# A change to a kernel

A Trainium2 kernel in Tile. Each change is traced through the code before it is run; then its result is given, and at the end why.

## The inputs

From the reference program:

~~~python
D_MODEL = 1024
BATCH = 1
SEQ = 1024
DEPTH = 2
GRID_W = 64
CTX_LEN = 256
CHUNK = 128
WINDOW = 128
HEAD_DIM = 64
N_GROUPS = 4
GROUP_WIDTH = D_MODEL // N_GROUPS
MIX_WIDTH = N_GROUPS * GROUP_WIDTH
N_HEADS = GROUP_WIDTH // HEAD_DIM
N_KV_HEADS = N_HEADS // 2
KV_WIDTH = N_KV_HEADS * HEAD_DIM
IN_SPLITS = (2 * GROUP_WIDTH, GROUP_WIDTH,
             GROUP_WIDTH, GROUP_WIDTH, GROUP_WIDTH, GROUP_WIDTH,
             GROUP_WIDTH, KV_WIDTH, KV_WIDTH, GROUP_WIDTH,
             GROUP_WIDTH, KV_WIDTH, KV_WIDTH, GROUP_WIDTH)
IN_WIDTH = 11 * GROUP_WIDTH + 4 * KV_WIDTH
ROPE_BASE = 10000.0
RMS_EPS = 1e-6
ATTN_SCALE = HEAD_DIM ** -0.5
NEG_INF = -1e30
kernel_name = 'hybrid_parallel_group_flow_block'
_drawn_inputs = setup_inputs
def setup_inputs(seed: int = 0) -> dict:
    key = jax.random.key(seed)
    ks = jax.random.split(key, 20)
    f32 = jnp.float32
    nrm = lambda k, shape, s: jax.random.normal(k, shape, f32) * s
    base_rate = jnp.asarray(np.log(-np.log(1.0 - 2.0 ** (-5.0 - np.arange(N_HEADS)))), f32)
    return {
        'x': nrm(ks[0], (BATCH, SEQ, D_MODEL), 1.0),
        'c': nrm(ks[1], (BATCH, D_MODEL), 1.0),
        'ctx': nrm(ks[2], (BATCH, CTX_LEN, D_MODEL), 1.0),
        'c_ctx': nrm(ks[3], (D_MODEL,), 1.0),
        'norm_gain': 1.0 + nrm(ks[4], (DEPTH, D_MODEL), 0.02),
        'w_mod': nrm(ks[5], (DEPTH, D_MODEL, 3 * D_MODEL), 0.5 * D_MODEL ** -0.5),
        'b_mod': nrm(ks[6], (DEPTH, 3 * D_MODEL), 0.01),
        'w_in': nrm(ks[7], (DEPTH, D_MODEL, IN_WIDTH), D_MODEL ** -0.5),
        'w_out': nrm(ks[8], (DEPTH, MIX_WIDTH, D_MODEL), MIX_WIDTH ** -0.5),
        'mlp_mix': nrm(ks[9], (DEPTH, N_HEADS, CHUNK, CHUNK), CHUNK ** -0.5),
        'mlp_bias': 1.0 + nrm(ks[10], (DEPTH, N_HEADS, CHUNK), 0.1),
        'ret_decay_fwd': base_rate + nrm(ks[11], (DEPTH, N_HEADS), 0.05),
        'ret_decay_bwd': base_rate + nrm(ks[12], (DEPTH, N_HEADS), 0.05),
        'ret_norm': 1.0 + nrm(ks[13], (DEPTH, N_HEADS, HEAD_DIM), 0.02),
        'attn_q_norm': 1.0 + nrm(ks[14], (DEPTH, HEAD_DIM), 0.02),
        'attn_k_norm': 1.0 + nrm(ks[15], (DEPTH, HEAD_DIM), 0.02),
        'swa_q_norm': 1.0 + nrm(ks[16], (DEPTH, HEAD_DIM), 0.02),
        'swa_k_norm': 1.0 + nrm(ks[17], (DEPTH, HEAD_DIM), 0.02),
        'swa_sink': nrm(ks[18], (DEPTH, N_HEADS), 0.5),
    }
def setup_inputs(seed=0):
    import zlib
    import numpy as np
    out = dict(_drawn_inputs(seed))
    spreads = {}
    factors = {'norm_gain': 8.0,
     'b_mod': 5.959,
     'mlp_bias': 5.8,
     'ret_norm': 52.703,
     'attn_q_norm': 8.0,
     'attn_k_norm': 8.0,
     'swa_q_norm': 8.0,
     'swa_k_norm': 8.0,
     'swa_sink': 8.0}
    for name, (base, spread) in spreads.items():
        noise = np.random.default_rng([zlib.crc32(name.encode()), seed]).standard_normal(out[name].shape)
        drawn = base * np.exp(spread * noise) if base else spread * noise
        out[name] = jnp.asarray(drawn.astype(out[name].dtype))
    for name, factor in factors.items():
        out[name] = (out[name] * factor).astype(out[name].dtype)
    return out
~~~

## The kernel

This version passes the check below. Parts that the changes do not touch are left out, as marked.

~~~python
import heapq
from collections import deque
import numpy as np
import concourse.bacc as bacc
import concourse.bass as bass
import concourse.tile as tile
from concourse import mybir
from concourse.bass_utils import run_bass_kernel_spmd
F32 = mybir.dt.float32
F32R = mybir.dt.float32r
BF16 = mybir.dt.bfloat16
F16 = mybir.dt.float16
AF = mybir.ActivationFunctionType
ALU = mybir.AluOpType
AX = mybir.AxisListType
DEPTH = 2
NL = 8
NT = 10
KT = 8
GROUPS = ["C0", "gg", "C1", "sg", "D0", "D1", "v", "ua0", "Ba0", "Bb0", "Ba1", "Bb1", "ua1"]
BLOCKS = {"A0": 0, "B0": 1, "B1": 2, "C0": 3, "C1": 4, "D0": 5, "D1": 6, "A1": 7}
BLOCK_ORDER = [0, 2, 3, 4, 5, 6, 7, 1]
NG = len(GROUPS)
TERMS = ((0, 0), (0, 1), (1, 0))
CHUNKS = ((0, 4), (4, 4), (8, 2))
P_SCALE = 16384.0
QK_SCALE = 4096.0
GELU_C = 0.7978845608028654
AV_DELAY = 3
BUFS = {"ga": 5, "gv": 5, "gg": 2, "gd": 4, "sm": 8}
def _group_columns():
    r = np.arange
    cols = {"gg": r(2304, 2560), "sg": r(3072, 3328), "v": r(256, 512)}
    for p in range(2):
        a, b = r(128 * p, 128 * p + 128), r(64 * p, 64 * p + 64)
        cols[f"C{p}"] = np.concatenate([1792 + a, 2048 + b, 2176 + b])
        cols[f"D{p}"] = np.concatenate([2560 + a, 2816 + b, 2944 + b])
        cols[f"ua{p}"] = np.concatenate([a, 512 + a])
        cols[f"Ba{p}"] = np.concatenate([1024 + a, 1280 + a])
        cols[f"Bb{p}"] = np.concatenate([768 + a, 1536 + a])
    return cols
def _constants():
    f = np.float32
    p = np.arange(128)
    parts = {}
    parts["ident"] = np.eye(128, dtype=f)
    sel = np.zeros((128, 2), f)
    sel[[0, 32, 64, 96], 0] = 1.0
    sel[[1, 33, 65, 97], 1] = 1.0
    parts["sel"] = sel
    parts["colj"] = np.stack([127 - p, p], axis=1).astype(f)
    t = np.arange(1024)
    inv = (f(1.0) / (f(10000.0) ** (np.arange(0, 32, 2, dtype=f) / f(32)))).astype(f)
    ar = (t // 64).astype(f)[:, None] * inv[None, :]
    ac = (t % 64).astype(f)[:, None] * inv[None, :]
    ang = np.concatenate([ar, ar, ac, ac], axis=-1).astype(f)
    sign = np.where((np.arange(64) % 32) < 16, -1.0, 1.0)
    parts["cos"] = np.cos(ang.astype(np.float64)).astype(f).reshape(8, 128, 64).transpose(1, 0, 2).reshape(128, 512)
# ... lines 59 to 70 left out
    for k, a in parts.items():
        where[k] = (n, n + a.shape[1])
        n += a.shape[1]
    return np.concatenate(list(parts.values()), axis=1).astype(f), where
def build(nc, tc, A, dbg=None):
    from contextlib import ExitStack
    with ExitStack() as es, tc.manual_schedule():
        Program(nc, tc, A, es, dbg or {}).run()
class Program:
    def __init__(self, nc, tc, A, es, dbg):
        self.tc, self.A = tc, A
        self.V, self.S, self.G, self.T, self.SP = dbg.get("engines", (nc.vector, nc.scalar, nc.gpsimd, nc.tensor, nc.sync))
        pool = lambda n, **k: es.enter_context(tc.tile_pool(name=n, bufs=1, **k))
        self.cp, self.wp, self.gp = pool("const"), pool("w"), pool("gen")
        self.dp = pool("scratch", space=bass.MemoryType.DRAM)
        self.pp = pool("ps", space=bass.MemoryType.PSUM)
        self.uid = 0
        self.n = self.seq = self.next = 0
        self.due, self.jobs = [], deque()
        self.lc = [None] * DEPTH
        self.mods = [{} for _ in range(DEPTH)]
        self.ready = [-1] * NT
        self.groups = []
        self.mixed_at = 0
        for l in range(DEPTH):
            self.groups += [A["win"][l, i] for i in range(NG)] + [A["wout"][l, i] for i in range(4)]
        self.gi = -1
        self.wt = {}
        self.raws = {}
    def nm(self, s):
        self.uid += 1
        return f"{s}_{self.uid}"
    def tile(self, pool, shape, dt, tag, n, bufs=1):
        return pool.tile(list(shape), dt, tag=tag, name=self.nm(n), bufs=bufs)
    def ga(self, shape=(128, 512), dt=F32, n="ga"):
        return self.tile(self.gp, shape, dt, "ga", n, BUFS["ga"])
    def gv(self, shape=(128, 512), dt=F32, n="gv"):
        return self.tile(self.gp, shape, dt, "gv", n, BUFS["gv"])
    def gg(self, shape=(128, 512), dt=F32, n="gg"):
        return self.tile(self.gp, shape, dt, "gg", n, BUFS["gg"])
    def gd(self, shape=(128, 512), dt=F32, n="gd"):
        return self.tile(self.gp, shape, dt, "gd", n, BUFS["gd"])
    def sm(self, e, n="sm"):
        return self.tile(self.gp, (128, 16), F32, "sm" + e, n, BUFS["sm"])
    def pj(self, n="pj"):
        return self.tile(self.pp, (128, 512), F32, "pj", n, 2)
    def pm(self, n="pm"):
        return self.tile(self.pp, (128, 512), F32, "pm", n, 3)
    def later(self, d, fn):
        self.seq += 1
        heapq.heappush(self.due, (self.n + d, self.seq, fn))
    def hook(self):
        self.n += 1
        while self.due and self.due[0][0] <= self.n:
            heapq.heappop(self.due)[2]()
        if self.jobs and self.n >= self.next:
            fn, gap = self.jobs.popleft()
            fn()
            self.next = self.n + gap
    def drain(self):
        while self.due or self.jobs:
            self.hook()
    def load_raw(self, g, q):
        if g < len(self.groups):
            r = self.raws[g, q] = self.tile(self.wp, (128, 512), F32, "raw", "raw", 4)
            self.SP.dma_start(out=r, in_=self.groups[g][:, 2 * q:2 * q + 2, :].rearrange("p a b -> p (a b)"))
    def split_w(self, g, q):
        if g < len(self.groups):
            rv = self.raws.pop((g, q)).rearrange("p (a b) -> p a b", a=2)
            w = self.tile(self.wp, (128, 2, 2, 256), F32R, "w", "w", 5)
            self.S.activation(w[:, :, 0, :], rv, AF.Copy)
            self.V.tensor_sub(w[:, :, 1, :], rv, w[:, :, 0, :].bitcast(F32))
            self.wt.setdefault(g, []).append(w)
    def next_group(self, mod=None):
        self.gi += 1
        g = self.gi + 1
        self.later(1, lambda: self.load_raw(g, 0))
        self.later(3, lambda: self.split_w(g, 0))
        if mod is not None:
            box = {}
            self.later(5, lambda: self.mod_load(mod, box))
# ... lines 152 to 157 left out
    def tail(self):
        g = self.gi + 1
        return {2 * q: (lambda q=q: self.split_w(g, q)) for q in (1, 2, 3)}
    def unit_a(self, W, pair, last=False, layer=None):
        ps = self.pj("ua")
# ... lines 163 to 174 left out
    def unit_b(self, W, b, ch, last=False):
        t0, n = CHUNKS[ch]
        ps = self.pj("ub")
        tail = self.tail() if last else {}
        for k in range(KT):
            if k % (2 if n == 4 else 4) == 0:
                self.hook()
            if k in tail:
                tail[k]()
            for m, (sa, sb) in enumerate(TERMS):
                self.T.matmul(ps[:, :128 * n], W[k // 2][:, k % 2, sa, 128 * b:128 * b + 128], self.HT[:, t0:t0 + n, k, sb, :],
                              start=(k == 0 and m == 0), stop=(k == KT - 1 and m == 2))
        return ps
    def constants(self):
        A, V, S, SP, cp = self.A, self.V, self.S, self.SP, self.cp
        _, self.cw = _constants()
        cw = self.cw
        self.first, self.small = cw["cos"][0], cw["da"][0]
        cc = cp.tile([128, KT, 2], F32, name="cc")
        SP.dma_start(out=cc, in_=A["cc"])
        cst = self.cst = cp.tile([128, self.small], F32, name="cst")
        SP.dma_start(out=cst[:, :self.first], in_=A["consts"][:, :self.first])
        C = lambda k: cst[:, cw[k][0]:cw[k][1]]
        self.ident, self.sel, self.colj = C("ident"), C("sel"), C("colj")
        self.cos = C("cos").rearrange("p (t d) -> p t d", t=8)
        self.sin = C("sin").rearrange("p (t d) -> p t d", t=8)
        self.mask = cp.tile([128, 1024], BF16, name="mask")
        self.mhalf = cp.tile([128, 16], F32, name="mhalf")
        V.memset(self.mhalf, -0.5)
        cth = cp.tile([128, KT, 2], F32, name="cth")
        S.activation(cth, cc, AF.Tanh, scale=0.5)
        self.cond = cp.tile([128, KT, 32], F32, name="cond")
        V.memset(self.cond, 0.0)
        V.scalar_tensor_tensor(cth, cth, 1.0, cc, ALU.add, ALU.mult)
        V.tensor_scalar(self.cond[:, :, 0:2], cth, 0.5, None, ALU.mult)
        self.HT = cp.tile([128, NT, KT, 2, 128], F32R, name="HT")
        dp = self.dp
        self.x1 = dp.tile([NL, 128, 1024], F32, name="x1")
        self.mxd = [dp.tile([NT, 128, KT, 128], F32, name=f"mxd{l}") for l in range(DEPTH)]
        self.gated = [dp.tile([2, 1024], F32, name=f"gate{l}") for l in range(DEPTH)]
        self.sgd = [dp.tile([2, 2, 128, NT * 128], F32, name=f"silu{l}") for l in range(DEPTH)]
        self.svd = [dp.tile([2, 128, NT * 128], F32, name=f"svt{l}") for l in range(DEPTH)]
    def more_constants(self):
        cw, c = self.cw, self.A["consts"]
        self.SP.dma_start(out=self.cst[:, self.first:], in_=c[:, self.first:self.small])
        for i in range(2):
            mf = self.gd(n="mf")
            self.SP.dma_start(out=mf, in_=c[:, cw["mask"][0] + 512 * i:cw["mask"][0] + 512 * i + 512])
            self.V.tensor_copy(self.mask[:, 512 * i:512 * i + 512], mf)
    def mod_setup(self, l):
        m, cp = self.mods[l], self.cp
        m["gcol"] = self.tile(cp, (128, KT), F32, "gcol", "gcol")
        self.SP.dma_start(out=m["gcol"], in_=self.A["gaincol"][l])
        m["bcol"] = self.tile(cp, (128, 24), F32, "bcol", "bcol")
        self.SP.dma_start(out=m["bcol"], in_=self.A["bmodcol"][l])
        m["A"] = self.tile(cp, (128, KT, 2), F32, "modA", "modA")
        m["B"] = self.tile(cp, (128, KT, 2), F32, "modB", "modB")
    def mod_load(self, mod, box):
        l, n = mod
        box["raw"] = []
        for q in range(4):
            r = self.tile(self.wp, (128, 512), F32, "raw", "raw", 4)
            self.SP.dma_start(out=r.rearrange("p (a b) -> p a b", a=2), in_=self.A["wmod"][l][:, 2 * q:2 * q + 2, 256 * n:256 * n + 256])
            box["raw"].append(r)
    def mod_products(self, mod, raw, box):
        ps = box["ps"] = self.pm("mod")
        for h in range(2):
            for q in range(4):
                self.T.matmul(ps[32 * q:32 * q + 32, 0:256], self.cond[:, 2 * q + h, :], raw[q][:, 256 * h:256 * h + 256],
                              start=(h == 0), stop=(h == 1))
    def mod_evac(self, mod, box):
        box["ms"] = self.ga(n="ms")
        self.S.activation(box["ms"][:, 0:256], box["ps"][:, 0:256], AF.Copy)
    def mod_finish(self, mod, box):
        l, n = mod
        m, ms, V = self.mods[l], box["ms"], self.V
# ... lines 251 to 271 left out
    def mod_store(self, mod, box):
        l, n = mod
        if n >= 8:
            o = 256 * (n - 8)
            self.SP.dma_start(out=self.gated[l][:, o:o + 256], in_=box["go"][0:2, 0:256])
    def rstd(self, ss, n, inv):
        t, r = self.sm("g", "rt"), self.sm("g", "rr")
        self.G.tensor_scalar(t[:, :n], ss, inv, 1e-6, ALU.mult, ALU.add)
        self.G.tensor_tensor(r[:, :n], t[:, :n], self.mhalf[:, :n], ALU.pow)
        return r
    def evac(self, ps, n=512):
        o = self.ga(n="ev")
        self.S.activation(o[:, :n], ps[:, :n], AF.Copy)
        return o
    def turn(self, dst, src, n, name):
        for i in range(n):
            self.T.transpose(dst[:, 128 * i:128 * i + 128], src[:, 128 * i:128 * i + 128], self.ident)
    def norm_pair(self, l, pair, x, steps):
        V, S, G = self.V, self.S, self.G
# ... lines 291 to 299 left out
        def part(q):
            k0 = 2 * q
            pt = self.pm("pt")
            pv = pt.rearrange("p (k t j) -> p k t j", k=2, t=2)
            for k in range(2):
                for i in range(2):
                    self.T.transpose(pv[:, k, i, :], x[:, i, 128 * (k0 + k):128 * (k0 + k) + 128], self.ident)
            self.later(steps[1], lambda: shift(q, pt))
        def shift(q, pt):
            k0 = 2 * q
            hf = self.ga(n="hf")
            for k in range(2):
                S.activation(hf[:, 256 * k:256 * k + 256], pt[:, 256 * k:256 * k + 256], AF.Identity,
                             scale=m["A"][:, k0 + k, c:c + 1], bias=m["B"][:, k0 + k, c:c + 1])
            self.later(steps[2], lambda: split(q, hf))
        def split(q, hf):
            hv = hf.rearrange("p (k t j) -> p t k j", k=2, t=2)
            hi, lo = (self.HT[:, 2 * pair:2 * pair + 2, 2 * q:2 * q + 2, s, :] for s in range(2))
            V.tensor_copy(hi, hv)
            G.tensor_sub(lo, hv, hi.bitcast(F32))
            if q == 3:
                self.ready[2 * pair] = self.ready[2 * pair + 1] = l
        for q in range(4):
            self.later(steps[0] + q * steps[3], lambda q=q: part(q))
    def layer_consts(self, l):
        A, V, S, SP, cp = self.A, self.V, self.S, self.SP, self.cp
        lc = self.lc[l] = {}
        t = lambda shape, n, tag=None: self.tile(cp, shape, F32, tag or n, n)
        mr = self.gd(n="mixr")
        SP.dma_start(out=mr.rearrange("p (h j) -> p h j", h=4), in_=A["mix"][l].rearrange("h i j -> i h j"))
        mb, rn, lg, lq, cd, sk = t((128, 4), "mbias"), t((128, 2), "rn"), t((128, 8), "lg"), t((128, 4), "lq"), t((128, 4), "cd"), t((128, 8), "sink")
        for dst, src in ((mb, "mbias"), (rn, "rnorm"), (lg, "rdall"), (lq, "rdpair"), (cd, "rdfb")):
            SP.dma_start(out=dst, in_=A[src][l])
        SP.dma_start(out=sk[:, 0:4], in_=A["sink"][l:l + 1, :].to_broadcast([128, 4]))
        gains = {}
        for gi, typ in enumerate("CD"):
# ... lines 336 to 340 left out
        for typ in "CD":
# ... lines 342 to 354 left out
        mt = lc["mixT"] = t((128, 4, 128), "mixT")
# ... lines 356 to 359 left out
        S.activation(cd, cd, AF.Exp, scale=-128.0)
# ... lines 361 to 366 left out
        def mix():
            pt = self.pm("mixp")
            self.turn(pt, mr, 4, "mix")
            V.tensor_copy(mt.rearrange("p h j -> p (h j)"), pt)
        self.later(2, mix)
    def decay_tables(self, l):
        V, S, lc = self.V, self.S, self.lc[l]
        tab = self.gd(n="tab")
        self.SP.dma_start(out=tab, in_=self.A["consts"][:, self.cw["da"][0]:self.cw["da"][0] + 512])
        da, db, rf, rb = (tab[:, 128 * i:128 * i + 128] for i in range(4))
        dec = lc["dec"] = self.tile(self.ap, (128, 4, 128), F32, "vf", "dec", 1)
        qd = lc["qd"] = self.tile(self.ap, (128, 2, 2, 128), F32, "HL", "qd", 3)
# ... lines 379 to 387 left out
    def nchunks(self):
        return 2 if self.last else 3
    def branches(self, l):
        self.l, self.last = l, l == DEPTH - 1
        sts = [{}, {}]
        with self.tc.tile_pool(name=f"att{l}", bufs=1, reuse_waits="tile") as self.ap:
            for gi, g in enumerate(GROUPS):
# ... lines 395 to 399 left out
                W = self.next_group(mod)
# ... lines 401 to 422 left out
    def qkv_group(self, W, typ, p):
        V, S, G = self.V, self.S, self.G
        l, lc = self.l, None
        qk = self.tile(self.ap, (128, NT, 4, 128), F16, "qkt", "qkt", 2)
        vf = self.tile(self.ap, (128, NT, 64), F32, "vf", "vf", 1)
        vh = self.tile(self.ap, (128, NT, 128), F16, "vh", "vh", 2)
        inv = self.tile(self.ap, (128, 1), F32, f"inv{typ}{p}", "inv", 1)
        def first(pair, ps):
            raw = self.evac(ps).rearrange("p (t c) -> p t c", t=2)
            sq = self.ga((128, 2, 192), n="sq")
            S.activation(sq, raw[:, :, 0:192], AF.Square)
            S.activation(vf[:, 2 * pair:2 * pair + 2, :], raw[:, :, 192:256], AF.Copy)
            self.later(1, lambda: second(pair, raw, sq))
        def second(pair, raw, sq):
            ss = self.sm("v", "ss")
            V.reduce_sum(ss[:, 0:6].rearrange("p (t h) -> p t h", t=2), sq.rearrange("p t (h d) -> p t h d", d=64), axis=AX.X)
            r = self.rstd(ss[:, 0:6], 6, 1.0 / 64)
            self.later(1, lambda: third(pair, raw, r))
        def third(pair, raw, r):
            qn = self.gv((128, 2, 192), n="qn")
            V.tensor_mul(qn.rearrange("p t (h d) -> p t h d", d=64), raw[:, :, 0:192].rearrange("p t (h d) -> p t h d", d=64),
                         r[:, 0:6].rearrange("p (t h) -> p t h", t=2).unsqueeze(3).to_broadcast([128, 2, 3, 64]))
            qg = self.gg((128, 2, 192), n="qg")
            G.tensor_mul(qg, qn, self.lc[l]["gain"][typ].unsqueeze(1).to_broadcast([128, 2, 192]))
            if pair < 4:
                self.later(1, lambda: fourth(pair, qg))
            else:
                self.later(1, lambda: sixth(pair, qg))
        def table(a, pair):
            return a[:, 2 * pair:2 * pair + 2, :].unsqueeze(2).to_broadcast([128, 2, 3, 64])
        def fourth(pair, qg):
            sw = self.ga((128, 12, 2, 16), n="sw")
            qv = qg.rearrange("p t (a b f) -> p (t a) b f", b=2, f=16)
            for b in range(2):
                S.activation(sw[:, :, b, :], qv[:, :, 1 - b, :], AF.Copy)
            qr = self.gv((128, 2, 192), n="qr")
            V.tensor_mul(qr.rearrange("p t (h d) -> p t h d", d=64), qg.rearrange("p t (h d) -> p t h d", d=64), table(self.cos, pair))
            self.later(1, lambda: fifth(pair, sw, qr))
        def fifth(pair, sw, qr):
            rt = self.gg((128, 2, 192), n="rt")
            G.tensor_mul(rt.rearrange("p t (h d) -> p t h d", d=64), sw.rearrange("p (t h a) b f -> p t h (a b f)", t=2, h=3), table(self.sin, pair))
            V.tensor_add(qr, qr, rt)
            self.later(1, lambda: sixth(pair, qr))
        def sixth(pair, qr):
            st = self.ga((128, 2, 4, 128), F16, n="st")
            q4 = qr[:, :, 0:128].rearrange("p t (h d) -> p t h d", d=64)
            k4 = qr[:, :, 128:192].unsqueeze(2).to_broadcast([128, 2, 2, 64])
            kv = lambda b: st[:, :, b, :].rearrange("p t (u d) -> p t u d", u=2)
            S.activation(st[:, :, 0:2, 0:64], q4, AF.Copy)
            S.activation(kv(2), k4, AF.Copy)
            V.tensor_sub(st[:, :, 0:2, 64:128], q4, st[:, :, 0:2, 0:64])
            V.tensor_sub(kv(3), k4, kv(2))
            self.later(1, lambda: self.SP.dma_start_transpose(
                out=qk[:, 2 * pair:2 * pair + 2, :, :].rearrange("p t b j -> p (t b) j"), in_=st.rearrange("p t b j -> p (t b j)")))
        def largest():
            vm, va = self.sm("v", "vm"), self.sm("g", "va")
            V.tensor_reduce(vm[:, 0:1], vf.rearrange("p t d -> p (t d)"), axis=AX.X, op=ALU.max, apply_absolute_value=True)
            G.partition_all_reduce(va[:, 0:1], vm[:, 0:1], 128, bass.bass_isa.ReduceOp.max)
            self.later(1, lambda: split(va))
        def split(va):
            vs = self.sm("v", "vs")
            V.tensor_scalar(vs[:, 0:1], va[:, 0:1], 1.0 / P_SCALE, 1e-30, ALU.mult, ALU.max)
            V.reciprocal(vs[:, 1:2], vs[:, 0:1])
            V.tensor_scalar(inv, vs[:, 0:1], 0.5 / P_SCALE, None, ALU.mult)
            G.tensor_scalar(vh[:, :, 0:64], vf, vs[:, 1:2], 1.0, ALU.mult, ALU.mult)
            self.later(1, lambda: V.scalar_tensor_tensor(vh[:, :, 64:128], vf, vs[:, 1:2], vh[:, :, 0:64], ALU.mult, ALU.subtract))
        def queue():
            for ch in range(self.nchunks()):
                t0, n = CHUNKS[ch]
                box = {}
                for t in range(t0, t0 + n):
                    self.attend(typ, p, qk, vh, inv, t, t0, n, box)
        for pair in range(5):
            ps = self.unit_a(W, pair, last=pair == 4, layer=l)
# ... lines 497 to 499 left out
    def attend(self, typ, p, qk, vh, inv, t, t0, n, box):
        V, S, G, T, SP = self.V, self.S, self.G, self.T, self.SP
        l, mask = self.l, self.mask
        msk = None
        if t >= NL:
            keys = [8, 9]
        elif typ == "C":
            keys = list(range(NT))
        elif t == 0:
            keys, msk = [1, 0, 8, 9], mask[:, 512:1024]
        elif t == NL - 1:
            keys, msk = [8, 9, t - 1, t], mask[:, 0:512]
        else:
            keys, msk = [8, 9, t - 1, t, t + 1], mask[:, 0:640]
        nk = len(keys)
        w = 128 * nk
        halves = [keys] if nk <= 5 else [keys[:5], keys[5:]]
        def scores(h):
            sp = self.tile(self.pp, (128, 1536), F32, "S", "S", 1)
            i = 0
            while i < nk:
                m = 1
                while i + m < nk and keys[i + m] == keys[i] + m and (i + m) % 4:
                    m += 1
                for b in (2, 3):
                    T.matmul(sp[:, 128 * i:128 * (i + m)], qk[:, t, h, :], qk[:, keys[i]:keys[i] + m, b, :], start=(b == 2), stop=(b == 3))
                i += m
            self.later(1, lambda: exps(h, sp))
        def exps(h, sp):
            lc = self.lc[l]
            cx, cn = lc["c"][typ]
            mx, sv = self.sm("v", "mx"), self.sm("s", "sx")
            P = self.tile(self.ap, (128, 1280), F32, "P", "P", 1)
            src = sp
            if msk is None:
                V.reduce_max(mx[:, 0:1], sp[:, :w], axis=AX.X)
            else:
                V.tensor_tensor_reduce(out=P[:, :w], in0=sp[:, :w], in1=msk, scale=1.0, scalar=-3e38, op0=ALU.add, op1=ALU.max, accum_out=mx[:, 0:1])
                src = P
            if typ == "C":
                V.tensor_scalar(mx[:, 1:2], mx[:, 0:1], cn, None, ALU.mult)
            else:
                V.tensor_scalar(mx[:, 1:2], mx[:, 0:1], cn, lc["nsink"][:, 2 * p + h:2 * p + h + 1], ALU.mult, ALU.min)
            S.activation(P[:, :w], src[:, :w], AF.Exp, scale=cx, bias=mx[:, 1:2], accum_out=sv[:, 0:1])
            if typ == "D":
                S.activation(sv[:, 1:2], lc["sink"][:, 2 * p + h:2 * p + h + 1], AF.Exp, bias=mx[:, 1:2])
            self.later(1, lambda: parts(h, P, sv))
        def parts(h, P, sv):
            pt = self.tile(self.ap, (128, 2, 10, 128), F16, "PT", "PT", 3)
            rs = self.sm("v", "rs")
            if typ == "C":
                V.tensor_scalar(rs[:, 0:1], sv[:, 0:1], 1.0 / P_SCALE, None, ALU.mult)
            else:
                V.tensor_scalar(rs[:, 0:1], sv[:, 0:1], sv[:, 1:2], 1.0 / P_SCALE, ALU.add, ALU.mult)
            V.reciprocal(rs[:, 1:2], rs[:, 0:1])
            o = 0
            for i, ks in enumerate(halves):
                m = 128 * len(ks)
                HL = self.tile(self.ap, (128, 1280), F16, "HL", "HL", 3)
                G.tensor_scalar(HL[:, 0:m], P[:, o:o + m], rs[:, 1:2], 1.0, ALU.mult, ALU.mult)
                V.scalar_tensor_tensor(HL[:, m:2 * m], P[:, o:o + m], rs[:, 1:2], HL[:, 0:m], ALU.mult, ALU.subtract)
                SP.dma_start_transpose(out=pt[:, i, 0:2 * len(ks), :], in_=HL[:, 0:2 * m])
                o += m
            self.later(AV_DELAY, lambda: values(h, pt))
        def values(h, pt):
            O = self.pm("O")
            for hf, ks in enumerate(halves):
                for j, kt in enumerate(ks):
                    for pl in range(2):
                        T.matmul(O[:, 0:128], vh[:, kt, :], pt[:, hf, pl * len(ks) + j, :],
                                 start=(hf == 0 and j == 0 and pl == 0), stop=(hf == len(halves) - 1 and j == len(ks) - 1 and pl == 1))
            self.later(1, lambda: out(h, O))
        def out(h, O):
            i = t - t0
            if i == 0 and h == 0:
                box["M"] = self.gv(n="M")
            M = box["M"]
            tt = self.ga(n="ot")
            a, b = 64 * h, 64 - 64 * h
            S.activation(tt[a:a + 64, 0:128], O[b:b + 64, 0:128], AF.Copy)
            V.tensor_add(M[a:a + 64, 128 * i:128 * i + 128], O[a:a + 64, 0:128], tt[a:a + 64, 0:128])
            if i == n - 1 and h == 1:
                gt = self.gd(n="gt")
                SP.dma_start(out=gt[:, :128 * n], in_=self.sgd[l][0 if typ == "C" else 1, p, :, 128 * t0:128 * (t0 + n)])
                self.later(2, lambda: gate(M, gt))
        def gate(M, gt):
            V.scalar_tensor_tensor(M[:, :128 * n], M[:, :128 * n], inv, gt[:, :128 * n], ALU.mult, ALU.mult)
            self.later(1, lambda: self.store_mixed(BLOCKS[f"{typ}{p}"], t0, n, M))
        ga, gb = (2, 2) if nk > 5 else (1, 1)
        self.jobs.append((lambda: scores(0), ga))
        self.jobs.append((lambda: scores(1), gb))
    def store_mixed(self, blk, t0, n, src):
        dst = self.mxd[self.l][t0:t0 + n, :, blk, :].rearrange("t p j -> p t j")
        self.SP.dma_start(out=dst, in_=src[:, :128 * n].rearrange("p (t j) -> p t j", t=n))
    def silu2(self, ps, n, then):
        raw = self.evac(ps, n)
        th = self.ga(n="th")
        self.S.activation(th[:, :n], raw[:, :n], AF.Tanh, scale=0.5)
        def fin():
            o = self.gv(n="sl")
            self.V.scalar_tensor_tensor(o[:, :n], th[:, :n], 1.0, raw[:, :n], ALU.add, ALU.mult)
            then(o)
        self.later(1, fin)
    def gelu2(self, ps, n, then):
        raw = self.evac(ps, n)
        w = self.ga(n="gsq")
        self.S.activation(w[:, :n], raw[:, :n], AF.Square)
        def poly():
            self.V.tensor_scalar(w[:, :n], w[:, :n], 0.044715, 1.0, ALU.mult, ALU.add)
            self.V.tensor_mul(w[:, :n], w[:, :n], raw[:, :n])
            self.S.activation(w[:, :n], w[:, :n], AF.Tanh, scale=GELU_C)
            self.later(1, fin)
        def fin():
            o = self.gv(n="ge")
            self.V.scalar_tensor_tensor(o[:, :n], w[:, :n], 1.0, raw[:, :n], ALU.add, ALU.mult)
            then(o)
        self.later(1, poly)
    def gate_group(self, W, gi):
        for b in range(2):
            for ch in range(self.nchunks()):
                t0, n = CHUNKS[ch]
                def store(o, b=b, t0=t0, n=n):
                    self.later(1, lambda: self.SP.dma_start(out=self.sgd[self.l][gi, b, :, 128 * t0:128 * (t0 + n)], in_=o[:, :128 * n]))
                last = b == 1 and ch == self.nchunks() - 1
                self.silu2(self.unit_b(W, b, ch, last), 128 * n, store)
    def v_group(self, W):
        V, S, T = self.V, self.S, self.T
        lc = self.lc[self.l]
        npair = 4 if self.last else 5
        def mix(g, pair):
            mo = self.pm("mo")
            for h in range(4):
                for c in range(2):
                    T.matmul(mo[:, 256 * c + 64 * h:256 * c + 64 * h + 64], lc["mixT"][:, h, :],
                             g[:, 256 * c + 64 * h:256 * c + 64 * h + 64], start=True, stop=True)
            self.later(1, lambda: bias(mo, pair))
        def bias(mo, pair):
            sv = self.gv(n="sv")
            for c in range(2):
                V.scalar_tensor_tensor(sv[:, 256 * c:256 * c + 256].rearrange("p (h d) -> p h d", d=64),
                                       mo[:, 256 * c:256 * c + 256].rearrange("p (h d) -> p h d", d=64), 0.5,
                                       lc["mbias"].unsqueeze(2).to_broadcast([128, 4, 64]), ALU.mult, ALU.add)
            self.later(2, lambda: turn(sv, pair))
        def turn(sv, pair):
            pt = self.pm("svt")
            for b in range(2):
                for c in range(2):
                    T.transpose(pt[:, 256 * b + 128 * c:256 * b + 128 * c + 128], sv[:, 256 * c + 128 * b:256 * c + 128 * b + 128], self.ident)
            self.later(1, lambda: store(pt, pair))
        def store(pt, pair):
            so = self.evac(pt)
            self.later(1, lambda: [self.SP.dma_start(out=self.svd[self.l][b, :, 256 * pair:256 * pair + 256], in_=so[:, 256 * b:256 * b + 256])
                                   for b in range(2)])
# ... lines 653 to 655 left out
    def ua_group(self, W, p):
        V, G, l = self.V, self.G, self.l
        for ch in range(self.nchunks()):
# ... lines 659 to 661 left out
            def got_u(u, box=box):
                box["u"] = u
            def got_g(g, box=box, t0=t0, n=n, w=w):
                m = self.gv(n="mm")
                V.scalar_tensor_tensor(m[:, :w], box["u"][:, :w], 0.25, g[:, :w], ALU.mult, ALU.mult)
                sv = self.gd(n="svl")
                self.SP.dma_start(out=sv[:, :w], in_=self.svd[l][p, :, 128 * t0:128 * t0 + w])
                def fin():
                    G.tensor_mul(m[:, :w], m[:, :w], sv[:, :w])
                    if p == 0:
                        self.later(1, lambda: self.store_mixed(BLOCKS["A0"], t0, n, m))
                    else:
                        self.later(1, lambda: self.split_mixed(t0, n, BLOCKS["A1"], 1, m[:, :w].rearrange("p (t k j) -> p t k j", t=n, k=1)))
                self.later(2, fin)
            self.gelu2(self.unit_b(W, 0, ch), w, got_u)
            self.silu2(self.unit_b(W, 1, ch, ch == self.nchunks() - 1), w, got_g)
            if p == 1:
                for t in range(t0, t0 + n):
                    for part in ((0, 4), (4, 3)):
                        self.mixed_at = max(self.mixed_at, self.n) + 1
                        self.later(self.mixed_at - self.n, lambda t=t, part=part: self.load_mixed(t, *part))
    def ret_kv_group(self, W, p, st):
        V, S, T, lc = self.V, self.S, self.T, self.lc[self.l]
        kv = st["kv"] = self.tile(self.ap, (128, NT, 2, 64), F32, "P", "kv", 1)
        ss = st["S"] = self.tile(self.ap, (128, NT, 2, 64), F32, "PT", "st", 3)
        kvt = self.tile(self.ap, (128, 2, NT * 128), F32, "qkt", "kvt", 2)
        kT = st["kT"] = kvt[:, 0, :]
        vt = st["v"] = kvt[:, 1, :].rearrange("p (t j) -> p t j", t=NT)
        def turn(t0, n, w, vT):
            pk, pt = self.pm("ktp"), self.pm("vtp")
            self.turn(pk, kT[:, 128 * t0:128 * t0 + w], n, "k")
            self.turn(pt, vT, n, "v")
            self.later(1, lambda: scale(t0, n, w, pk, pt))
        def scale(t0, n, w, pk, pt):
            pkv = pk.rearrange("p (t h d) -> p t h d", h=2, d=64)
            kfs = []
            for h in range(2):
                kf = self.gv((128, 4, 2, 64), n="kf")
                for fb in range(2):
                    V.tensor_scalar(kf[:, :n, fb, :], pkv[:, :n, h, :], lc["kd"][:, fb, 2 * p + h:2 * p + h + 1], None, ALU.mult)
                kfs.append(kf)
            S.activation(vt[:, t0:t0 + n, :], pt[:, :w].rearrange("p (t j) -> p t j", t=n), AF.Copy)
            self.later(1, lambda: prods(t0, n, w, kfs))
        def prods(t0, n, w, kfs):
            po = self.pm("kvp")
            for h in range(2):
                for i in range(n):
                    T.matmul(po[:, 128 * i + 64 * h:128 * i + 64 * h + 64], kfs[h][:, i].rearrange("p f d -> p (f d)"),
                             vt[:, t0 + i, 64 * h:64 * h + 64], start=True, stop=True)
            self.later(1, lambda: keep(t0, n, w, po))
        fs, bs = [8, 9, 0, 1, 2, 3, 4, 5, 6, 7], [9, 8, 7, 6, 5, 4, 3, 2, 1, 0]
        def keep(t0, n, w, po):
            V.tensor_copy(kv[:, t0:t0 + n].rearrange("p t h d -> p (t h d)"), po[:, :w])
            if t0 == 8:
                V.memset(ss[0:64, 8], 0.0)
                V.memset(ss[64:128, 9], 0.0)
                scan(0, fs, range(2))
            elif t0 == 0:
                scan(0, fs, range(2, 6))
            else:
                scan(64, bs, range(0, 3))
                scan(0, fs, range(6, 9))
                self.later(1, lambda: scan(64, bs, range(3, 6)))
                self.later(2, lambda: scan(64, bs, range(6, 9)))
        def scan(lo, seq, steps):
            for s in steps:
                a, b = seq[s], seq[s + 1]
                for h in range(2):
                    V.scalar_tensor_tensor(ss[lo:lo + 64, b, h, :], ss[lo:lo + 64, a, h, :], lc["cd"][lo:lo + 64, 2 * p + h:2 * p + h + 1],
                                           kv[lo:lo + 64, a, h, :], ALU.mult, ALU.add)
        for ch in (2, 0, 1):
            t0, n = CHUNKS[ch]
            w = 128 * n
            ps = self.unit_b(W, 0, ch)
            S.activation(kT[:, 128 * t0:128 * t0 + w], ps[:, :w], AF.Copy, scale=0.125)
            ps = self.unit_b(W, 1, ch, ch == 1)
            vT = self.evac(ps, w)
            self.later(2, lambda t0=t0, n=n, w=w, vT=vT: turn(t0, n, w, vT))
    def ret_out_group(self, W, p, st):
        V, S, T, lc = self.V, self.S, self.T, self.lc[self.l]
        ss, kT, vt = st["S"], st["kT"], st["v"]
        def queries(ps, t0, n, w, box):
            qT = self.evac(ps, w)
            qs = []
            for h in range(2):
                q = self.tile(self.ap, (128, 512), F32, "HL", "qs", 3)
                for fb in range(2):
                    V.tensor_mul(q[64 * fb:64 * fb + 64, :w].rearrange("p (t j) -> p t j", t=n),
                                 qT[64 * h:64 * h + 64, :w].rearrange("p (t j) -> p t j", t=n),
                                 lc["qd"][64 * h:64 * h + 64, p, fb, :].unsqueeze(1).to_broadcast([64, n, 128]))
                qs.append(q)
            self.later(2, lambda: scores(qT, qs, t0, n, w, box))
        def scores(qT, qs, t0, n, w, box):
            pcs = []
            for h in range(2):
                pc = self.pm("sc")
                for i in range(n):
                    t = t0 + i
                    T.matmul(pc[:, 128 * i:128 * i + 128], kT[64 * h:64 * h + 64, 128 * t:128 * t + 128],
                             qT[64 * h:64 * h + 64, 128 * i:128 * i + 128], start=True, stop=True)
                pcs.append(pc)
            self.later(1, lambda: decay(pcs, qs, t0, n, w, box))
        def decay(pcs, qs, t0, n, w, box):
            sc = []
            for h in range(2):
                sb = self.tile(self.ap, (128, 512), F32, "vh", "sb", 2)
                V.tensor_mul(sb[:, :w].rearrange("p (t j) -> p t j", t=n), pcs[h][:, :w].rearrange("p (t j) -> p t j", t=n),
                             lc["dec"][:, 2 * p + h, :].unsqueeze(1).to_broadcast([128, n, 128]))
                sc.append(sb)
            self.later(2, lambda: outs(sc, qs, t0, n, w, box))
        def outs(sc, qs, t0, n, w, box):
            y = self.pm("y")
            for i in range(n):
                for h in range(2):
                    o = y[:, 128 * i + 64 * h:128 * i + 64 * h + 64]
                    T.matmul(o, sc[h][:, 128 * i:128 * i + 128], vt[:, t0 + i, 64 * h:64 * h + 64], start=True, stop=False)
                    T.matmul(o, qs[h][:, 128 * i:128 * i + 128], ss[:, t0 + i, h, :], start=False, stop=True)
            self.later(1, lambda: norm(y, t0, n, w, box))
        def norm(y, t0, n, w, box):
            yr = self.evac(y, w)
            sq = self.ga(n="ysq")
            S.activation(sq[:, :w], yr[:, :w], AF.Square)
            s8 = self.sm("v", "ys")
            V.reduce_sum(s8[:, :2 * n], sq[:, :w].rearrange("p (t d) -> p t d", d=64), axis=AX.X)
            r = self.rstd(s8[:, :2 * n], 2 * n, 1.0 / 64)
            self.later(2, lambda: scale(yr, r, t0, n, w, box))
        def scale(yr, r, t0, n, w, box):
            yv = yr[:, :w].rearrange("p (t d) -> p t d", d=64)
            V.tensor_mul(yv, yv, r[:, :2 * n].unsqueeze(2).to_broadcast([128, 2 * n, 64]))
            self.later(1, lambda: turn(yr, t0, n, w, box))
        def turn(yr, t0, n, w, box):
            yt = self.pm("yt")
            self.turn(yt, yr, n, "y")
            self.later(1, lambda: gate(yt, t0, n, w, box))
        def gate(yt, t0, n, w, box):
            m = self.gv(n="ym")
            V.scalar_tensor_tensor(m[:, :w], yt[:, :w], lc["rn"][:, p:p + 1], box["rg"][:, :w], ALU.mult, ALU.mult)
            self.later(1, lambda: self.store_mixed(BLOCKS[f"B{p}"], t0, n, m))
        for ch in range(self.nchunks()):
# ... lines 801 to 805 left out
            def got(o, box=box):
                box["rg"] = o
            self.silu2(ps, w, got)
    def split_mixed(self, t0, n, k0, nk, src):
        hi, lo = (self.HT[:, t0:t0 + n, k0:k0 + nk, s, :] for s in range(2))
        if nk == 1:
            hi, lo, src = (a.rearrange("p t k j -> p (t k) j") for a in (hi, lo, src))
        elif n == 1:
            hi, lo, src = (a.rearrange("p t k j -> p (t k) j") for a in (hi, lo, src))
        self.S.activation(hi, src, AF.Copy)
        self.V.tensor_sub(lo, src, hi.bitcast(F32))
    def load_mixed(self, t, k0, nk):
        mr = self.gd(n="mr")
        self.SP.dma_start(out=mr[:, :128 * nk], in_=self.mxd[self.l][t, :, k0:k0 + nk, :].rearrange("p k j -> p (k j)"))
        self.later(2, lambda: self.split_mixed(t, 1, k0, nk, mr[:, :128 * nk].rearrange("p (t k j) -> p t k j", t=1, k=nk)))
    def finish_branches(self):
        while self.jobs:
            self.hook()
    def project(self, l, x_in):
        V, G, SP, A, last = self.V, self.G, self.SP, self.A, self.last
        npair = 4 if last else 5
        with self.tc.tile_pool(name=f"res{l}", bufs=1, reuse_waits="tile") as rp:
            XR = [rp.tile([128, 2, 1024], F32, name=f"xr{l}_{i}") for i in range(npair)]
            gb = [rp.tile([128, 1024], F32, name=f"gb{l}_{c}") for c in range(1 if last else 2)]
            for c in range(len(gb)):
                SP.dma_start(out=gb[c], in_=self.gated[l][c:c + 1, :].to_broadcast([128, 1024]))
            for n in range(4):
                W = self.next_group()
# ... lines 834 to 858 left out
    def run(self):
        self.constants()
        A, SP = self.A, self.SP
        self.mod_setup(0)
        with self.tc.tile_pool(name="start", bufs=1, reuse_waits="tile") as sp:
            xt = {}
            def load_x(pair):
                xt[pair] = self.tile(sp, (128, 2, 1024), F32, "xt", "xt", 3)
                SP.dma_start(out=xt[pair], in_=self.x_in0(pair))
            boxes = []
            order = (4, 0, 5, 1, 6, 2, 7, 3)
            for i, n in enumerate(order):
                wm = self.tile(sp, (128, 4, 512), F32, "wm", "wm", 3)
                SP.dma_start(out=wm.rearrange("p q (h c) -> p (q h) c", h=2), in_=A["wmod"][0][:, :, 256 * n:256 * n + 256])
                if i == 5:
                    load_x(0)
                box = {}
                self.mod_products((0, n), [wm[:, q, :] for q in range(4)], box)
                self.mod_evac((0, n), box)
                boxes.append((n, box))
                if i:
                    self.mod_finish((0, boxes[i - 1][0]), boxes[i - 1][1])
            for q in range(4):
                self.load_raw(0, q)
            load_x(1)
            self.mod_finish((0, boxes[7][0]), boxes[7][1])
            for q in range(4):
                self.split_w(0, q)
            load_x(2)
            for pair in range(5):
                self.norm_pair(0, pair, xt[pair], (1, 0, 1, 1))
                for _ in range(5):
                    self.hook()
                if pair + 3 < 5:
                    load_x(pair + 3)
            self.more_constants()
        for l in range(DEPTH):
            self.branches(l)
            self.project(l, self.x_in0 if l == 0 else self.x_in1)
    def x_in0(self, i):
        if i < 4:
            return self.A["x"][256 * i:256 * i + 256, :].rearrange("(t p) c -> p t c", p=128)
        return self.A["ctx"].rearrange("(t p) c -> p t c", p=128)
    def x_in1(self, i):
        return self.x1[2 * i:2 * i + 2].rearrange("t p c -> p t c")
# ... lines 904 to 930 left out
def kernel(**inputs):
    arrays = {f"in_{k}": v for k, v in layout(**inputs).items()}
    nc = bacc.Bacc("TRN2", target_bir_lowering=False, num_devices=1)
    aps = {k[3:]: nc.dram_tensor(k, v.shape, mybir.dt.from_np(v.dtype), kind="ExternalInput").ap() for k, v in arrays.items()}
    aps["out"] = nc.dram_tensor("out", (1024, 1024), F32, kind="ExternalOutput").ap()
    with tile.TileContext(nc) as tc:
        build(nc, tc, aps)
    r = run_bass_kernel_spmd(nc, [arrays], core_ids=[0])
    return np.asarray(r.results[0]["out"]).reshape(1, 1024, 1024)
~~~

## The check

Each version is built for the chip and then run in the instruction-level simulator with its race detector on. The run must end, and the outputs must be finite and agree with the reference within bounds. A version can fail by a data race, a semaphore race, a deadlock, NaN or inf, wrong values, a read of memory that it has not written, or a refusal by the build. The simulator fills memory that was never written with NaN and refuses most reads of bytes that still belong to an earlier tile. Tile gives a tile its slot at its first write; tiles of one tag take their slots in the order in which the code first writes them, while other ready work may be reordered; a deadlock over slots is found when the kernel is built.

## Change 1, to the kernel above

~~~diff
--- before.py
+++ after.py
@@ -27,6 +27,7 @@
 QK_SCALE = 4096.0
 GELU_C = 0.7978845608028654
 AV_DELAY = 3
+HI_DELAY, LO_DELAY, P_BUFS, HL_BUFS = 1, 1, 1, 3
 BUFS = {"ga": 5, "gv": 5, "gg": 2, "gd": 4, "sm": 8}
 def _group_columns():
     r = np.arange
@@ -201,6 +202,8 @@
         self.mask = cp.tile([128, 1024], BF16, name="mask")
         self.mhalf = cp.tile([128, 16], F32, name="mhalf")
         V.memset(self.mhalf, -0.5)
+        self.zero = cp.tile([128, 1], F32, name="zero")
+        V.memset(self.zero, 0.0)
         cth = cp.tile([128, KT, 2], F32, name="cth")
         S.activation(cth, cc, AF.Tanh, scale=0.5)
         self.cond = cp.tile([128, KT, 32], F32, name="cond")
@@ -528,63 +531,73 @@
         def exps(h, sp):
             lc = self.lc[l]
             cx, cn = lc["c"][typ]
-            mx, sv = self.sm("v", "mx"), self.sm("s", "sx")
-            P = self.tile(self.ap, (128, 1280), F32, "P", "P", 1)
-            src = sp
-            if msk is None:
-                V.reduce_max(mx[:, 0:1], sp[:, :w], axis=AX.X)
-            else:
-                V.tensor_tensor_reduce(out=P[:, :w], in0=sp[:, :w], in1=msk, scale=1.0, scalar=-3e38, op0=ALU.add, op1=ALU.max, accum_out=mx[:, 0:1])
-                src = P
+            mx = self.sm("v", "mx")
+            if "sum" not in box:
+                box["sum"] = self.sm("s", "sum")
+            sv, col = box["sum"], 2 * (t - t0) + h
+            P = self.tile(self.ap, (128, 1280), F32, "P", "P", P_BUFS)
+            add = self.zero.to_broadcast([128, w]) if msk is None else msk
+            V.tensor_tensor_reduce(out=P[:, :w], in0=sp[:, :w], in1=add, scale=1.0, scalar=-3e38, op0=ALU.add, op1=ALU.max, accum_out=mx[:, 0:1])
             if typ == "C":
                 V.tensor_scalar(mx[:, 1:2], mx[:, 0:1], cn, None, ALU.mult)
             else:
                 V.tensor_scalar(mx[:, 1:2], mx[:, 0:1], cn, lc["nsink"][:, 2 * p + h:2 * p + h + 1], ALU.mult, ALU.min)
-            S.activation(P[:, :w], src[:, :w], AF.Exp, scale=cx, bias=mx[:, 1:2], accum_out=sv[:, 0:1])
+            S.activation(P[:, :w], P[:, :w], AF.Exp, scale=cx, bias=mx[:, 1:2], accum_out=sv[:, col:col + 1])
             if typ == "D":
-                S.activation(sv[:, 1:2], lc["sink"][:, 2 * p + h:2 * p + h + 1], AF.Exp, bias=mx[:, 1:2])
-            self.later(1, lambda: parts(h, P, sv))
-        def parts(h, P, sv):
-            pt = self.tile(self.ap, (128, 2, 10, 128), F16, "PT", "PT", 3)
-            rs = self.sm("v", "rs")
-            if typ == "C":
-                V.tensor_scalar(rs[:, 0:1], sv[:, 0:1], 1.0 / P_SCALE, None, ALU.mult)
-            else:
-                V.tensor_scalar(rs[:, 0:1], sv[:, 0:1], sv[:, 1:2], 1.0 / P_SCALE, ALU.add, ALU.mult)
-            V.reciprocal(rs[:, 1:2], rs[:, 0:1])
+                S.activation(sv[:, 8 + col:9 + col], lc["sink"][:, 2 * p + h:2 * p + h + 1], AF.Exp, bias=mx[:, 1:2])
+            self.later(HI_DELAY, lambda: high(h, P))
+        def high(h, P):
+            hls = []
             o = 0
             for i, ks in enumerate(halves):
                 m = 128 * len(ks)
-                HL = self.tile(self.ap, (128, 1280), F16, "HL", "HL", 3)
-                G.tensor_scalar(HL[:, 0:m], P[:, o:o + m], rs[:, 1:2], 1.0, ALU.mult, ALU.mult)
-                V.scalar_tensor_tensor(HL[:, m:2 * m], P[:, o:o + m], rs[:, 1:2], HL[:, 0:m], ALU.mult, ALU.subtract)
-                SP.dma_start_transpose(out=pt[:, i, 0:2 * len(ks), :], in_=HL[:, 0:2 * m])
+                HL = self.tile(self.ap, (128, 1280), F16, "HL", "HL", HL_BUFS)
+                S.activation(HL[:, 0:m], P[:, o:o + m], AF.Copy, scale=P_SCALE)
+                hls.append((HL, m, o))
                 o += m
+            self.later(LO_DELAY, lambda: low(h, P, hls))
+        def low(h, P, hls):
+            pt = self.tile(self.ap, (128, 2, 10, 128), F16, "PT", "PT", 3)
+            for i, (HL, m, o) in enumerate(hls):
+                V.scalar_tensor_tensor(HL[:, m:2 * m], P[:, o:o + m], P_SCALE, HL[:, 0:m], ALU.mult, ALU.subtract)
+                SP.dma_start_transpose(out=pt[:, i, 0:m // 64, :], in_=HL[:, 0:2 * m])
             self.later(AV_DELAY, lambda: values(h, pt))
         def values(h, pt):
             O = self.pm("O")
             for hf, ks in enumerate(halves):
                 for j, kt in enumerate(ks):
                     for pl in range(2):
-                        T.matmul(O[:, 0:128], vh[:, kt, :], pt[:, hf, pl * len(ks) + j, :],
+                        T.matmul(O[:, 0:128], pt[:, hf, pl * len(ks) + j, :], vh[:, kt, :],
                                  start=(hf == 0 and j == 0 and pl == 0), stop=(hf == len(halves) - 1 and j == len(ks) - 1 and pl == 1))
             self.later(1, lambda: out(h, O))
         def out(h, O):
             i = t - t0
             if i == 0 and h == 0:
                 box["M"] = self.gv(n="M")
-            M = box["M"]
+            M, c = box["M"], 128 * i + 64 * h
             tt = self.ga(n="ot")
-            a, b = 64 * h, 64 - 64 * h
-            S.activation(tt[a:a + 64, 0:128], O[b:b + 64, 0:128], AF.Copy)
-            V.tensor_add(M[a:a + 64, 128 * i:128 * i + 128], O[a:a + 64, 0:128], tt[a:a + 64, 0:128])
+            S.activation(tt[:, 0:64], O[:, 64:128], AF.Copy)
+            V.tensor_add(M[:, c:c + 64], O[:, 0:64], tt[:, 0:64])
             if i == n - 1 and h == 1:
                 gt = self.gd(n="gt")
                 SP.dma_start(out=gt[:, :128 * n], in_=self.sgd[l][0 if typ == "C" else 1, p, :, 128 * t0:128 * (t0 + n)])
-                self.later(2, lambda: gate(M, gt))
-        def gate(M, gt):
-            V.scalar_tensor_tensor(M[:, :128 * n], M[:, :128 * n], inv, gt[:, :128 * n], ALU.mult, ALU.mult)
-            self.later(1, lambda: self.store_mixed(BLOCKS[f"{typ}{p}"], t0, n, M))
+                sv, rs = box["sum"], self.sm("v", "rs")
+                if typ == "D":
+                    V.tensor_add(rs[:, 8:8 + 2 * n], sv[:, 0:2 * n], sv[:, 8:8 + 2 * n])
+                    V.reciprocal(rs[:, 0:2 * n], rs[:, 8:8 + 2 * n])
+                else:
+                    V.reciprocal(rs[:, 0:2 * n], sv[:, 0:2 * n])
+                mv = M[:, :128 * n].rearrange("p (t d) -> p t d", d=64)
+                V.tensor_mul(mv, mv, rs[:, 0:2 * n].unsqueeze(2).to_broadcast([128, 2 * n, 64]))
+                self.later(1, lambda: turn(M, gt))
+        def turn(M, gt):
+            pt = self.pm("mt")
+            self.turn(pt, M, n, "m")
+            self.later(1, lambda: gate(pt, gt))
+        def gate(pt, gt):
+            m = self.gv(n="mg")
+            V.scalar_tensor_tensor(m[:, :128 * n], pt[:, :128 * n], inv, gt[:, :128 * n], ALU.mult, ALU.mult)
+            self.later(1, lambda: self.store_mixed(BLOCKS[f"{typ}{p}"], t0, n, m))
         ga, gb = (2, 2) if nk > 5 else (1, 1)
         self.jobs.append((lambda: scores(0), ga))
         self.jobs.append((lambda: scores(1), gb))
~~~

### Trace

1. The diff by hunk.
 - Constants: `HI_DELAY, LO_DELAY, P_BUFS, HL_BUFS = 1, 1, 1, 3`.
 - `constants`: new `self.zero`, [128,1] F32, memset by VectorE.
 - `exps`: the max always goes through `tensor_tensor_reduce` into P (tag "P", `P_BUFS`). Row sums move to `box["sum"]` (tag "sms"), columns `col` and `8+col`.
 - `parts` becomes `high` (ScalarE writes HL's first half) and `low` (VectorE writes its second half, then the DMA transpose into PT). Normalisation leaves this place.
 - `values`: matmul operands swapped, so O is [query, hi|lo].
 - `out`: adds the column halves into M at `c = 128*i + 64*h`, then scales by reciprocal sums.
 - New `turn` (pm tile "mt") and a `gate` writing a new gv tile "mg".

2. `self.zero`. `V.memset(self.zero, 0.0)` runs in `constants()`, before any `exps`. `to_broadcast([128, w])` is a step-0 read from SBUF, while in0 is PSUM. The Trainium skill's PSUM page lets a VectorE instruction take at most one tensor input from PSUM, and here there is exactly one. Legal.

3. Is P's value range safe in F16 without normalisation? For C the bias is `cn` times the max. For D it is the minimum of that and `nsink`. The sign and size of `cx` and `cn` are set in lines left out of `layer_consts`. If they are opposite, exp is at most 1, and `scale=P_SCALE` gives at most 16384, below F16's 65504. The old HL held P·16384/sum, and the new M holds that product before division by the sum, so `inv = vs·0.5/P_SCALE` still fits.

4. Sum columns. For n=4, `col = 2*(t-t0)+h` runs 0..7 and the sinks 8..15, within 16. For n=2 it runs 0..3 and 8..11. The reads `sv[:, 0:2*n]` and `sv[:, 8:8+2*n]` match what was written. The last `out` runs after every `exps` of its box. `rs` reads 8..8+2n, which `V.tensor_add` has just written. Closed.

5. Layout. `T.matmul(O[:, 0:128], pt[...], vh[:, kt, :])` contracts over key partitions: lhsT is [key, query], rhs is [key, 128], both F16. O[:, 0:64] is v-hi and O[:, 64:128] is v-lo. At i=3, h=1, c=448 and M[:, 448:512] is filled. The view `(t d)` with d=64 has index 2i+h, equal to `col`. `self.turn(pt, M, n, "m")` turns each [query, (h d)] block into [(h d), query], the layout the old M had for `gate`. Every column below 128n is written before `turn`. The inner name `turn` does not hide `self.turn`.

6. Could ScalarE and VectorE meet in O's bank? ScalarE reads O[:, 64:128] into tt; VectorE's add reads tt, so it follows that copy. `gate` reads the new pm tile after the transposes. Ordered by data.

7. gv and gd. M was held until `store_mixed`, three hooks after the last `out`; now its last reader is `turn`, one hook after. "mg" lives from `gate` to the store, one hook. `gt` still waits two hooks. No growth in peak demand is visible.

8. P has one slot. Does its last reader come before the next head's first write? The old `parts` was the last reader, one hook after `exps`. The last reader is now `low`, two hooks after. Where the gap is 1 (`nk <= 5`), take heads A then B:
 - hook n: job `scores(A)` pushes exps(A) for n+1.
 - hook n+1: exps(A) writes P(A) and pushes high(A) for n+2; then job `scores(B)` pushes exps(B) for n+2 with a later seq.
 - hook n+2: high(A) reads P(A) and pushes low(A) for n+3; then exps(B) runs `V.tensor_tensor_reduce(out=P[:, :w], ...)`, the first write of P(B).
 - hook n+3: low(A) reads P(A) in `V.scalar_tensor_tensor(HL[:, m:2 * m], P[:, o:o + m], ...)`.
 The write of P(B) needs P(A)'s only slot, and P(A) has a reader that the code writes later.

9. Where does this occur? For C with 10 keys the gap is 2: scores(B) at n+2, exps(B) at n+3. low(A) was pushed at n+2 during the due items, before the job pushed exps(B), so it has the lower seq and runs first at n+3. Those heads close. C at t=8 and 9 has two keys and gap 1, so the first meeting is C0, layer 0, t=8, h=0 then h=1. Every D head (4 or 5 keys) repeats it.

10. Can the wait be met? Both instructions are on VectorE. With engine order as written, `tensor_tensor_reduce` of B waits for P(A)'s release, that release waits for low(A)'s `scalar_tensor_tensor`, and that stands behind the waiting instruction in the same queue. The Trainium skill states that VectorE's queue is strict FIFO, so nothing passes it. `build` opens `tc.manual_schedule()`, and the code places `exps`, `high` and `low` with `later`, which points to order as written.

11. If ready work may be moved forward, low(A) needs only HL(A), written by high(A) before exps(B), and a PT slot freed by earlier `values`. Neither depends on P(B), so a reordering scheduler could take low(A) first and break the cycle. The doubt rests on how the manual schedule treats this, which the printed lines do not show.

12. HL: C heads take two of the three slots, and high(B) comes after low(A) under gap 2. With gap 1 each head takes one: high(B) at n+3 follows low(A), so at most two are live. The store to `mxd` arrives one hook later than before; the hook counts against `load_mixed` are partly left out.

13. Weighing. Arithmetic, layout, sums and PSUM ordering close. The single-slot P fails in order as written: the last reader moved one hook past the next head's write, first at C0, t=8. Forecast: the build finds a deadlock over P's slot, unless low(A) may be scheduled ahead.

Verdict before the run: it deadlocks (chance of passing: 27 in 100).

### Result

The version deadlocked.

~~~text
DeadlockException: Deadlock detected!
Tile S_471_2431 (needed by I-2432, InstMatmult from kernel.py::528) is waiting for a slot of tag 'S' of pool 'ps' (bufs=1); all of that tag's slots are held by S_463_2384.
Tile P_470_2427 (needed by I-2428, InstCustomDveAnt from kernel.py::540) is waiting for a slot of tag 'P' of pool 'att0' (bufs=1); all of that tag's slots are held by P_456_2368.
If the tiles on a line above must be live at the same time, raise bufs= for their tag or give some of them another tag.
  line 949, in kernel: with tile.TileContext(nc) as tc:
~~~

## Trying a fix

Steps 8 to 10 found it: P_470, first written by I-2428 (line 540), waits for P_456, whose read in `low` comes later. S_471, for I-2432 (line 528), waits behind that reduction on S_463. `low` must precede the next `exps`; `HI_DELAY = 0` achieves this without a second P slot.

~~~diff
--- before.py
+++ after.py
@@ -28,5 +28,5 @@
 GELU_C = 0.7978845608028654
 AV_DELAY = 3
-HI_DELAY, LO_DELAY, P_BUFS, HL_BUFS = 1, 1, 1, 3
+HI_DELAY, LO_DELAY, P_BUFS, HL_BUFS = 0, 1, 1, 3
 BUFS = {"ga": 5, "gv": 5, "gg": 2, "gd": 4, "sm": 8}
 def _group_columns():
~~~

`high` now runs in the hook of `exps` and pushes `low` before the next job pushes its `exps`, so at gap 1 `low` has the lower seq. `low` and `values` regain the hooks of the old `parts` and `values`, and no space is added. HL stays within three slots. The remaining risk is the extra pm tile of `turn` beside O and other pm users, and the store one hook later; both rest partly on left-out lines. Chance of passing: 77 in 100.

The patched version passed the check.

The run confirms that with `HI_DELAY = 0` the order fits one P slot; nothing was run on a chip. This cures the fault, since P's last read really comes earlier in VectorE's order. It gives up the hook between `exps` and `high`; the rest of the change stands. The forecast's "the store one hook later" is false: `low`, `values` and `out` are back in their old hooks, and the store still follows the last `out` by three.

## Why change 1 failed

Where, under `tc.manual_schedule()`, the last use of one tile of a one-slot tag and the first write of the next tile are on one engine, that last use must stand before that first write in the order of the code. The rule comes from the single slot together with VectorE's order as written under `tc.manual_schedule()`: a wait on the slot also holds back the read that would free it.

Before the change `parts` read P one hook after `exps`. At gap 1 it was queued before the job that queued the next head's `exps`, so it stood first in the hook that they shared.

On a chip. The build stops while the instructions are being ordered, so no program exists and nothing reaches a chip.

The trace in hindsight. The trace's forecast was right, by the right cause. Steps 8 and 10 decided it, and both hold.

One step is false. Step 9: "Every D head (4 or 5 keys)" does not hold, since D heads at t=8 and 9 take `keys = [8, 9]`, two keys; the gap is still 1, so the finding stands.

Step 12's store one hook later belongs to the version before the patch, where `low` itself came a hook later.

The result settles step 11's doubt: the build did not take `low` of the first head ahead of `exps` of the next. Step 9's head, t=8, fits the pool att0, but the message does not name it. Step 3 leans on left-out lines of `layer_consts`; the patched version passes the check, but no run tested that step's range alone.

To carry over. When a change splits a step so that a tile's last reader moves to a later hook, list, for each gap, whether the next first write of that tag comes before that reader in code order on the same engine, and compare with the tag's `bufs`.
